# A change to a kernel

A Trainium2 kernel in Tile for eight cores. Each change is traced through the code before it is run; then its result is given, and at the end why.

## The inputs

From the reference program:

~~~python
D_MODEL = 1024
BATCH = 1
SEQ = 512
DEPTH = 2
GRID_W = 64
CTX_LEN = 256
N_MIXERS = 2
N_ATTN_LAYERS = (DEPTH + 1) // 2
N_SSM_LAYERS = DEPTH // 2
HEAD_DIM = 128
N_HEADS = D_MODEL // HEAD_DIM
N_KV_HEADS = 2
KV_REP = N_HEADS // N_KV_HEADS
Q_BLOCK = 128
ROPE_THETA = 10000.0
SSM_GROUP = 16
SSM_GROUPS = D_MODEL // SSM_GROUP
SSM_STATE = 64
STEP_MIN = 1e-3
STEP_MAX = 1e-1
D_FF = 2816
CONV_W = 3
N_MOD = 6
EPS = 1e-6
kernel_name = "hybrid_attn_s5_convffn_dit"
~~~

The reference program's inputs, by name, type and shape, before any split over the cores:

~~~text
x: bfloat16 [1, 512, 1024]
c: bfloat16 [1, 1024]
ctx: bfloat16 [1, 256, 1024]
c_ctx: bfloat16 [1024]
w_mod: bfloat16 [2, 1024, 6144]
b_mod: bfloat16 [2, 6144]
g_pre_mix: bfloat16 [2, 1024]
g_post_mix: bfloat16 [2, 1024]
g_pre_ffn: bfloat16 [2, 1024]
g_post_ffn: bfloat16 [2, 1024]
w_qkv: bfloat16 [1, 1024, 1536]
q_norm_g: bfloat16 [1, 128]
k_norm_g: bfloat16 [1, 128]
w_o: bfloat16 [1, 1024, 1024]
ssm_lambda_re: bfloat16 [1, 2, 64, 64]
ssm_lambda_im: bfloat16 [1, 2, 64, 64]
ssm_log_step: bfloat16 [1, 2, 64]
ssm_b_re: bfloat16 [1, 2, 64, 64, 16]
ssm_b_im: bfloat16 [1, 2, 64, 64, 16]
ssm_c_re: bfloat16 [1, 2, 64, 16, 64]
ssm_c_im: bfloat16 [1, 2, 64, 16, 64]
ssm_d: bfloat16 [1, 1024]
w_glu_a: bfloat16 [1, 1024, 1024]
w_glu_b: bfloat16 [1, 1024, 1024]
w_up: bfloat16 [2, 1024, 5632]
conv_w: bfloat16 [2, 3, 5632]
conv_b: bfloat16 [2, 5632]
w_down: bfloat16 [2, 2816, 1024]
~~~

## The kernel

This version passes the check below. Parts that the changes do not touch are left out, as marked.

~~~python
import math
import numpy as np
import concourse.bass as bass
from concourse import mybir
F32 = mybir.dt.float32
F16 = mybir.dt.float16
BF = mybir.dt.bfloat16
I32 = mybir.dt.int32
ACT = mybir.ActivationFunctionType
ALU = mybir.AluOpType
AX = mybir.AxisListType
GROUPS = [list(range(8))]
CORES = ("core_a", "core_b", "hbm")
EPS = 1e-6
KT = 8
NCTX, NLAT = 32, 64
FW = (128, 128, 96)
CTX, LAT = 0, 1
NS = (NCTX, NLAT)
def input_shard_spec():
    return {
        "c": (None, CORES),
# ... lines 23 to 34 left out
def _consts():
# ... lines 36 to 46 left out
    col = np.tile(np.arange(64, dtype=np.float32), 8)
# ... lines 48 to 54 left out
    c32 = np.concatenate([np.tile(pf[None], (64, 1)), np.tile(pb[None], (64, 1))]).astype(np.float32)
    return np.ascontiguousarray(c16), np.ascontiguousarray(c32)
class K:
    def __init__(self, tc, ins, out):
        self.tc, self.nc, self.ins, self.out = tc, tc.nc, ins, out
        self.uid = 0
        self.ut = {}
        self.pl, self.uid_mm = None, 0
        self.L = None
    def sync(self, inst, other):
        self.tc.add_manual_dep(
            inst.ins, other.ins.name,
            mybir.DependencyInfo(mybir.DependencyClass.Sync, mybir.DependencyReason.DATA), reason="gate")
    def table(self, name):
        self.nc.scalar.preload_act_table_set(name)
    def act(self, out, in_, func, **kw):
        return self.nc.scalar.activation(out, in_, func, **kw)
    def t(self, shape, dt, name, tag=None, pool=None, **kw):
        self.uid += 1
        pool = pool or self.sb
        return pool.tile(shape, dt, name=f"{name}_{self.uid}", tag=tag or f"{name}_{self.uid}", **kw)
    def rt(self, shape, dt, tag, pool=None):
        self.uid += 1
        return (pool or self.rot_pool).tile(shape, dt, name=f"{tag}_{self.uid}", tag=tag, bufs=2)
    def e2(self, shape, dt):
        self.uid += 1
        return self.E.tile(shape, dt, name=f"e2_{self.uid}", tag="e2", bufs=4)
    def ps(self):
        self.uid += 1
        if self.pl is not None and self.uid_mm % 7 >= 3:
            p = self.pl.tile([128, 512], F32, name=f"mx_{self.uid}", tag="mx", bufs=4)
        else:
            p = self.pp.tile([128, 512], F32, name=f"mm_{self.uid}", tag="mm", bufs=3)
        self.uid_mm += 1
        return p
    def ps2(self):
        self.uid += 1
        return self.pe.tile([128, 1024], F32, name=f"pair_{self.uid}", tag="pair", bufs=2)
    def psx(self):
        self.uid += 1
        return self.pp.tile([128, 512], F32, name=f"pre_{self.uid}", tag="pre", bufs=1)
    def psk(self):
        return self.ps()
    def coll(self, out, in_, kind, pat):
        with self.tc.collective(replica_groups=GROUPS, shared_outs=[out], sems=1) as cc:
            (r,) = cc.sems
            i = cc.remote_dma_broadcast_einops(out, in_, remote_sem=r, **{kind: pat})
            cc.wait_inc(r, i, acquire=[out])
    def block(self, outs):
        return self.tc.collective(replica_groups=GROUPS, shared_outs=outs, sems=len(outs))
    def send(self, cc, i, out, in_, kind):
        pat = {"repeat": "R p f -> S p R f", "rearrange": "R p S f -> S p R f"}[kind]
        n = cc.remote_dma_broadcast_einops(out, in_, remote_sem=cc.sems[i], **{kind: pat})
        cc.wait_inc(cc.sems[i], n, acquire=[out])
    def warm(self, n):
        p = self.psx()
        for _ in range(n):
            self.nc.tensor.matmul(p[:], lhsT=self.ones[:], rhs=self.wtile[:], start=True, stop=True)
    def allgather(self, out, in_):
        self.coll(out, in_, "repeat", "R p f -> S p R f")
    def alltoall(self, out, in_):
        self.coll(out, in_, "rearrange", "R p S f -> S p R f")
    def evac(self, i, out, in_):
        if i % 2 == 0:
            return self.nc.vector.tensor_copy(out, in_)
        return self.act(out, in_, ACT.Identity)
    def run(self):
        tc, nc = self.tc, self.nc
        E = mybir.EngineType
        with tc.sbuf_pool(name="sb", bufs=1) as self.sb, tc.sbuf_pool(name="rot", bufs=2) as self.rot_pool, \
                tc.psum_pool(name="pp", bufs=1) as self.pp, \
                tc.manual_schedule(engines={E.PE, E.DVE, E.Activation, E.SP, E.Pool}):
          with tc.sbuf_pool(name="early", bufs=1) as self.E, tc.psum_pool(name="pe", bufs=1) as self.pe:
            self.setup()
            self.entry()
            self.qkv()
            V, P = nc.vector, nc.gpsimd
            next(self.bc)
            next(self.bc)
            self.turn_weights(0, 0)
            next(self.bc)
            self.weights_sum(1)
            self.products(P, (2,))
            self.wo(LAT)
            bl = self.boundary(LAT, self.pwo[LAT], self.PM[0, 0], self.G[0, 1], self.S[0, 1], 0)
            self.drain(self.bc)
            self.gather_h(CTX)
            next(bl)
            self.turn_weights(0, 1)
            next(bl)
            self.turn_weights(1, 0)
            self.conv_cols()
            self.mod_gemv(1, 0, 6, self.wm1)
            next(bl)
            self.mod_copy()
            self.warm(3)
            self.drain(bl)
            self.warm(2)
            self.gather_h(LAT)
            self.mod_gather()
            self.turn_weights(1, 1)
            self.products(P, (3,))
            self.table("silu_and_others")
          with tc.sbuf_pool(name="late", bufs=1, reuse_waits="tile") as self.L, \
                  tc.psum_pool(name="pl", bufs=1, reuse_waits="tile") as self.pl:
            self.U = self.t([64, 8, 16, 16], F16, "U", pool=self.L)
            P.memset(self.U[:].rearrange("p a b c -> p (a b c)"), 0.0)
            self.drain(self.ffn_up(0, CTX))
            up = self.ffn_up(0, LAT)
            next(up)
            self.drain(self.ffn_down(0, CTX))
            self.mod_finish()
            self.drain(up)
            self.table("natural_log_exp_and_others")
            down = self.ffn_down(0, LAT)
            next(down)
            self.kernel(0, 0)
            self.kernel(1, 0)
            self.drain(down)
            ec = self.ffn_end(0, CTX)
            next(ec)
            next(ec)
            self.weights_sum(2)
            next(ec)
            self.kernel(2, 0)
            next(ec)
            self.kernel(3)
            self.drain(ec)
            el = self.ffn_end(0, LAT)
            next(el)
            next(el)
# ... lines 186 to 203 left out
            self.warm(10)
            self.drain(self.ffn_up(1, LAT))
            self.table("natural_log_exp_and_others")
            self.drain(self.ffn_down(1, LAT))
            self.warm(5)
            self.drain(self.ffn_end(1, LAT))
    def drain(self, g):
        for _ in g:
            pass
    def load(self, out, in_, gate=None, eng=None):
        d = (eng or self.nc.sync).dma_start(out=out, in_=in_)
        if gate is not None:
            self.sync(d, gate)
        return d
    def setup(self):
        nc, ins, t = self.nc, self.ins, self.t
        self.pid = pid = nc.sync.partition_id()
        n16, n32 = _consts()
        k16, k32 = nc.inline_tensor(n16, name="k16"), nc.inline_tensor(n32, name="k32")
        self.H = H = (slice(0, 64), slice(64, 128))
        aq, gq = nc.scalar, nc.gpsimd
        self.ones = t([128, 128], BF, "ones")
        nc.vector.memset(self.ones[:], 1.0)
# ... lines 227 to 231 left out
        self.cvec = t([128, 2], BF, "cvec")
        self.load(self.cvec[:, 0:1], ins["c_ctx"].rearrange("(p f) -> p f", f=1), eng=aq)
        self.load(self.cvec[:, 1:2], ins["c"].rearrange("o (p f) -> p (o f)", f=1), eng=aq)
        wm0 = self.wm0 = t([128, 6144], BF, "wm0", tag="wm")
        self.load(wm0[:, 0:2048], ins["w_mod"][0][:, 0:2048])
        self.lst = t([128, 8], BF, "lst")
        self.lam = t([128, 2, 8], BF, "lam")
        self.c32 = t([128, n32.shape[1]], F32, "c32", pool=self.E)
        for d in range(2):
            for i, nm in enumerate(("ssm_lambda_im", "ssm_lambda_re")):
                self.load(self.lam[H[d], 1 - i, :], ins[nm][0][d].rearrange("g n -> n g"), eng=gq)
        for d in range(2):
            self.load(self.lst[H[d], :], ins["ssm_log_step"][0][d:d + 1, :].to_broadcast([64, 8]), eng=aq)
# ... lines 245 to 259 left out
        self.rope = t([128, 1024], F16, "rope", pool=self.E)
# ... lines 261 to 263 left out
    def columns_mm(self):
        nc = self.nc
        p = self.pcol = self.ps2()
        nc.tensor.matmul(p[:, 0:96], lhsT=self.vr1[:], rhs=self.ident[0:96, 0:96], start=True, stop=True)
        nc.tensor.matmul(p[:, 128:195], lhsT=self.vr2[:], rhs=self.ident[0:67, 0:67], start=True, stop=True)
    def columns_copy(self):
        nc, t, p = self.nc, self.t, self.pcol
        self.bT = t([128, 2, 6, 8], F32, "bT")
        self.act(self.bT[:].rearrange("p l m k -> p (l m k)"), p[:, 0:96], ACT.Identity)
        self.gT = t([128, 67], F32, "gT")
        self.act(self.gT[:], p[:, 128:195], ACT.Identity)
        self.gq = t([128, 2], F32, "gq")
        nc.vector.tensor_scalar(self.gq[:, 0:1], self.gT[:, 64:65], 128 ** -0.5, None, ALU.mult)
        nc.vector.tensor_copy(self.gq[:, 1:2], self.gT[:, 65:66])
        self.gd = self.gT[:, 66:67]
    def g(self, kind, l):
        o = 16 * kind + 8 * l
        return self.gT[:, o:o + 8]
    def load_qk(self, gate):
        ins, t, pid = self.ins, self.t, self.pid
        self.wqkv = t([128, KT, 3, 128], BF, "wqkv", pool=self.E)
        wq = ins["w_qkv"][0].rearrange("(k p) n -> p k n", p=128)
        kv = (pid // 4) * 128
        for i, o in ((1, kv + 1024), (0, pid * 128)):
            self.load(self.wqkv[:, :, i, :], wq[:, :, bass.ds(o, 128)], gate)
        for i in range(2):
            for d in range(2):
                self.load(self.crow[:, i, d, :], ins[("ssm_c_re", "ssm_c_im")[i]][0][d].rearrange("g c n -> (g c) n"), gate)
    def load_raw(self):
        for i in range(2):
            for d in range(2):
                self.load(self.raw[self.H[d], i], self.ins[("ssm_b_re", "ssm_b_im")[i]][0][d].rearrange("g n c -> n g c"), eng=self.nc.gpsimd)
    def bulk(self, gate):
        nc, ins, t, pid, H = self.nc, self.ins, self.t, self.pid, self.H
# ... lines 298 to 307 left out
        self.wm1 = self.t([128, 6144], BF, "wm1", tag="wm")
# ... lines 309 to 315 left out
    def load_ffn(self, l, gate):
        ins, t, pid = self.ins, self.t, self.pid
        wu = t([128, KT, 2, 352], BF, "wu", tag="wu")
        src = ins["w_up"][l].rearrange("(k p) n -> p k n", p=128)
        for h in (1, 0):
            self.load(wu[:, :, h, :], src[:, :, bass.ds(pid * 352 + 2816 * h, 352)], gate)
        wd = t([128, 3, 1024], BF, "wd", tag="wd")
        self.load(wd[:, 0:2, :], ins["w_down"][l][0:256, :].rearrange("(k p) n -> p k n", p=128), gate)
        self.load(wd[0:96, 2, :], ins["w_down"][l][256:352, :], gate)
        self.wu.append(wu)
        self.wd.append(wd)
    def conv_cols(self):
        nc = self.nc
        self.cv = self.t([128, 48], F32, "cv")
        p = self.psx()
        nc.tensor.matmul(p[:, 0:48], lhsT=self.vr3[:], rhs=self.ident[0:48, 0:48], start=True, stop=True)
        nc.vector.tensor_copy(self.cv[:], p[:, 0:48])
    def entry(self):
        nc, t, H = self.nc, self.t, self.H
        V = nc.vector
# ... lines 336 to 345 left out
        W = t([128, 3, 8], F32, "ssw", pool=self.E)
# ... lines 347 to 381 left out
        for s in range(2):
            n = NS[s]
            a = self.rt([128, KT * n], F16, "zm%d" % n)
            V.tensor_tensor(a[:].rearrange("p (k n) -> p k n", n=n), px[s][:, 0:KT * n].rearrange("p (k n) -> p k n", n=n), rbs[s][:].unsqueeze(1).to_broadcast([128, KT, n]), ALU.mult)
            xr.append(a)
            if s == 0:
                V.tensor_scalar(k, f0, 12582912.0, 12582912.0, ALU.add, ALU.subtract)
        V.tensor_sub(f0, f0, k)
        self.columns_copy()
        self.x = [t([128, KT * n], F32, "x0", tag="x%d" % s, bufs=2) for s, n in enumerate(NS)]
        self.act(mag[:], mag[:], ACT.Exp)
        self.table("silu_and_others")
        for s in range(2):
            self.act(self.x[s][:], px[s][:, 0:KT * NS[s]], ACT.Identity)
        self.mod_finish()
        G, S = self.G[0, 0], self.S[0, 0]
        self.ev = [t([128, 8, KT * n], F16, "ev", tag="ev%d" % s) for s, n in enumerate(NS)]
        with self.block([self.ev[0][:], self.ev[1][:]]) as cc:
            for s in range(2):
                n = NS[s]
                v3 = lambda a: a.rearrange("p (k n) -> p k n", n=n)
                bk = lambda a: a[:, s, :].unsqueeze(2).to_broadcast([128, KT, n])
                h = t([128, KT, n], F16, "h", tag="h%d" % s, bufs=2)
                V.tensor_tensor(v3(xr[s][:]), v3(xr[s][:]), bk(G), ALU.mult)
                V.tensor_tensor(h[:], v3(xr[s][:]), bk(S), ALU.add)
                self.send(cc, s, self.ev[s][:], h[:].rearrange("p k n -> p (k n)"), "repeat")
        inside = 2 * math.pi * (1.0 - 4e-7)
        self.act(f1, f0, ACT.Abs)
        self.act(f0, f0, ACT.Sin, scale=inside)
        self.act(f1, f1, ACT.Sin, scale=-inside, bias=self.eps[:, 2:3])
        self.table("natural_log_exp_and_others")
        self.pole_powers()
    def mod_gemv(self, l, m0, m1, wm):
        nc = self.nc
        p = self.psx()
        pv = p[:, 0:(m1 - m0) * 16].rearrange("p (c s) -> p c s", s=2)
        for c in range((m1 - m0) * 8):
            o = (m0 * 8 + c) * 128
            nc.tensor.matmul(pv[:, c, :], lhsT=wm[:, o:o + 128], rhs=self.silu[:], start=True, stop=True)
        self.pend = (l, m0, m1, pv)
    def mod_copy(self):
        l, m0, m1, pv = self.pend
        mine = self.t([128, 2, (m1 - m0) * 8], F32, "modp")
        cp = self.nc.vector.tensor_copy(mine[:], pv.rearrange("p c s -> p s c"))
        self.pend = (l, m0, m1, mine)
        return cp
    def mod_gather(self):
        l, m0, m1, mine = self.pend
        every = self.t([128, 8, 2 * (m1 - m0) * 8], F32, "mode", tag="mode")
        self.allgather(every[:], mine[:].rearrange("p s c -> p (s c)"))
        self.pend = (l, m0, m1, every)
    def mod_send(self):
        cp = self.mod_copy()
        self.mod_gather()
        return cp
    def mod_finish(self):
        nc, t = self.nc, self.t
# ... lines 439 to 445 left out
            self.pre_vec(l, 0)
        if m0 <= 4 < m1:
            self.pre_vec(l, 1)
        for i, m in ((0, 2), (1, 5)):
            if m0 <= m < m1:
                pm = self.PM[l, i] = t([128, 2, 8], F32, "PM")
                for s in range(2):
                    nc.vector.tensor_mul(pm[:, s], self.modT[:, l, s, m, :], self.g(1 + 2 * i, l))
    def pre_vec(self, l, i):
        nc = self.nc
        g = self.G[l, i] = self.t([128, 2, 8], F32, "G")
        for s in range(2):
            nc.vector.scalar_tensor_tensor(g[:, s], self.modT[:, l, s, 3 * i + 1, :], 1.0, self.g(2 * i, l), ALU.add, ALU.mult)
        self.S[l, i] = self.modT[:, l, :, 3 * i, :]
    def rsqrt(self, out, in_, scale, eps=0):
        P = in_.shape[0]
        w = in_.shape[1]
        ln = self.e2([P, w], F32) if w >= 256 else self.rt([P, w], F32, "ln%d" % w)
        self.act(ln[:], in_, ACT.Ln, scale=scale, bias=self.eps[0:P, eps:eps + 1])
        return self.act(out, ln[:], ACT.Exp, scale=-0.5)
    def qkv(self):
        nc, t = self.nc, self.t
        self.qT, self.kT = [None, None], [None, None]
        self.v = t([128, 6, 128], BF, "v", pool=self.E)
        def proj(s, which, p):
            n = NS[s]
            ev = self.ev[s][:].rearrange("p r (k n) -> p r k n", n=n)
            for k in range(KT):
                i = nc.tensor.matmul(p[:, 0:8 * n].rearrange("p (r n) -> p r n", n=n), lhsT=self.wqkv[:, k, which, :], rhs=ev[:, :, k, :], start=(k == 0), stop=(k == KT - 1))
            return i
        vt = t([128, 768], BF, "vt", pool=self.E)
        def values(s):
            p = self.ps()
            proj(s, 2, p)
            o, w = (0, 256) if s == CTX else (256, 512)
            self.act(vt[:, o:o + w], p[:, 0:w], ACT.Identity)
        def turn_values(a, b):
            if True:
                p = self.ps()
                for j in range(a, b):
                    nc.tensor.matmul(p[:, 128 * (j - a):128 * (j - a) + 128], lhsT=vt[:, 128 * j:128 * j + 128], rhs=self.ident, start=True, stop=True)
                self.evac(1 if a else 0, self.v[:, a:b, :].rearrange("p a b -> p (a b)"), p[:, 0:128 * (b - a)])
        def square(p):
            sq = self.rt([128, 512], BF, "sq", self.E)
            self.act(sq[:], p, ACT.Square)
            return sq
        def stat(sq):
            p2 = self.ps()
            nc.tensor.matmul(p2[:], lhsT=self.ones[:], rhs=sq[:], start=True, stop=True)
            rb = self.e2([128, 512], F32)
            self.rsqrt(rb[:], p2[:], 1.0 / 128)
            return rb
        def norm(p, which, rb, N):
            qn = t([128, N], F16, "qn", pool=self.E)
            nc.vector.scalar_tensor_tensor(qn[:], p, self.gq[:, which:which + 1], rb, ALU.mult, ALU.mult)
            return qn
        def rope(qn):
            p3 = self.ps()
            nc.tensor.matmul(p3[:], lhsT=self.rotm, rhs=qn[:], start=True, stop=True)
            a = self.rt([128, 512], F16, "ra", self.E)
            b = self.rt([128, 512], F16, "rbb", self.E)
            nc.vector.tensor_mul(a[:], qn[:], self.cos)
            nc.vector.tensor_mul(b[:], p3[:], self.sin)
            q = t([128, 512], F16, "qr", pool=self.E)
            nc.vector.tensor_add(q[:], a[:], b[:])
            return q
        def diag(m):
            nc.vector.reciprocal(m[:, 2:3], m[:, 1:2])
            dg = self.rt([128, 128], F16, "dgp", self.E)
            nc.vector.tensor_scalar(dg[:], self.ident, m[:, 2:3], None, ALU.mult)
            return dg
        def soften(pr, m, p):
            self.act(pr, p, ACT.Exp, bias=m[:, 0:1], accum_out=m[:, 1:2])
        send = [t([128, 8, n], BF, "os", pool=self.E) for n in NS]
        self.orecv = [t([128, 8, n], BF, "or") for n in NS]
        pc = self.ps()
        self.bulk(proj(CTX, 1, pc[:, 0:256]))
        proj(CTX, 0, pc[:, 256:512])
        sc = square(pc[:, 0:512])
        pl = [self.ps2(), self.ps2()]
        proj(LAT, 1, pl[0][:, 0:512])
        rc = stat(sc)
        sk = square(pl[0][:, 0:512])
        self.kT[CTX] = norm(pc[:, 0:256], 1, rc[:, 0:256], 256)
        self.qT[CTX] = norm(pc[:, 256:512], 0, rc[:, 256:512], 256)
        values(CTX)
        rk = stat(sk)
        self.output_matrix()
        proj(LAT, 0, pl[1][:, 0:512])
        psc = self.psx()
        mc = [self.rt([128, 3], F32, "mx", self.E) for _ in range(2)]
        cs = [slice(256 * i, 256 * i + 256) for i in range(2)]
        prc = t([128, 512], F16, "prc", pool=self.E)
        for i in range(2):
            nc.tensor.matmul(psc[:, cs[i]], lhsT=self.qT[CTX][:, 128 * i:128 * i + 128], rhs=self.kT[CTX][:], start=True, stop=True)
        turn_values(0, 2)
        sq = square(pl[1][:, 0:512])
        kn = norm(pl[0][:, 0:512], 1, rk[:], 512)
        self.kT[LAT] = rope(kn)
        for i in range(2):
            nc.vector.tensor_reduce(mc[i][:, 0:1], psc[:, cs[i]], axis=AX.X, op=ALU.max, negate=True)
        rq = stat(sq)
        for i in range(2):
            soften(prc[:, cs[i]], mc[i], psc[:, cs[i]])
        values(LAT)
        qn = norm(pl[1][:, 0:512], 0, rq[:], 512)
        self.qT[LAT] = rope(qn)
        dc = [diag(m) for m in mc]
        p = self.ps()
        for i in range(4):
            nc.tensor.matmul(p[:, 128 * i:128 * i + 128], lhsT=prc[:, 128 * i:128 * i + 128], rhs=dc[i // 2][:], start=True, stop=True)
        pTc = t([128, 4, 128], F16, "pTc", pool=self.E)
        self.act(pTc[:].rearrange("p a b -> p (a b)"), p[:], ACT.Identity)
        turn_values(2, 6)
        self.input_matrix()
        self.products(nc.gpsimd, (0, 1))
        ms, prs, pts, sp = {}, {}, {}, {}
        def scores(i):
            q = self.qT[LAT][:, 128 * i:128 * i + 128]
            p = sp[i] = self.ps2()
            nc.tensor.matmul(p[:, 256:512], lhsT=q, rhs=self.kT[CTX][:], start=True, stop=True)
            nc.tensor.matmul(p[:, 512:1024], lhsT=q, rhs=self.kT[LAT][:], start=True, stop=True)
        def peak(i):
            m = ms[i] = self.rt([128, 3], F32, "mx", self.E)
            nc.vector.tensor_reduce(m[:, 0:1], sp[i][:, 256:1024], axis=AX.X, op=ALU.max, negate=True)
        def turn(i, dg):
            pts[i] = [self.ps(), self.ps()]
            for j in range(6):
                nc.tensor.matmul(pts[i][j // 3][:, 128 * (j % 3):128 * (j % 3) + 128], lhsT=prs[i][:, 128 * j:128 * j + 128], rhs=dg[:], start=True, stop=True)
        def mix_ctx():
            p = self.psx()
            for i in range(2):
                for kt in range(2):
                    nc.tensor.matmul(p[:, 128 * i:128 * i + 128], lhsT=self.v[:, kt, :], rhs=pTc[:, 2 * i + kt, :], start=(kt == 0), stop=(kt == 1))
            self.act(send[CTX][:].rearrange("p a b -> p (a b)"), p[:, 0:256], ACT.Identity)
            self.alltoall(self.orecv[CTX][:], send[CTX][:])
        def copy_out(i, j):
            if i not in pTs:
                pTs[i] = self.rt([128, 6, 128], F16, "pT", self.E)
            self.evac(j, pTs[i][:, 3 * j:3 * j + 3, :].rearrange("p a b -> p (a b)"), pts[i][j][:, 0:384])
        def mix(i):
            p = po[i] = self.psx()
            for kt in range(6):
                nc.tensor.matmul(p[:, 0:128], lhsT=self.v[:, kt, :], rhs=pTs[i][:, kt, :], start=(kt == 0), stop=(kt == 5))
        def leave(i):
            self.act(send[LAT][:, 2 * i:2 * i + 2, :].rearrange("p a b -> p (a b)"), po[i][:, 0:128], ACT.Identity)
        pTs, po = {}, {}
        scores(0)
        scores(1)
        peak(0)
        mix_ctx()
        self.mod_gemv(0, 2, 6, self.wm0)
        for i in range(6):
            if i < 4:
                pr = prs[i] = self.rt([128, 768], F16, "pr", self.E)
                soften(pr[:], ms[i], sp[i][:, 256:1024])
            if 1 <= i < 5:
                copy_out(i - 1, 1)
            if i >= 2:
                leave(i - 2)
            if i < 3:
                peak(i + 1)
            if i < 4:
                dg = diag(ms[i])
            if 1 <= i < 5:
                copy_out(i - 1, 0)
            if i == 0:
                self.load(self.wm1[:], self.ins["w_mod"][1], self.mod_send())
            if i < 2:
                scores(i + 2)
            if i < 4:
                turn(i, dg)
            if 1 <= i < 5:
                mix(i - 1)
            if i == 3:
                self.pwo = [None, None]
                pc = self.ps()
                self.wo(CTX, pc, 0)
        self.alltoall(self.orecv[LAT][:], send[LAT][:])
        self.wo(CTX, pc, 1)
        self.mod_finish()
        self.weights_sum(0)
        self.bc = self.boundary(CTX, self.pwo[CTX], self.PM[0, 0], self.G[0, 1], self.S[0, 1], 0)
    def wo(self, s, p=None, half=None):
        nc = self.nc
        n = NS[s]
        p = p or self.ps()
        for m in range(8) if half is None else range(4 * half, 4 * half + 4):
            for k in range(KT):
                nc.tensor.matmul(p[:, m * n:(m + 1) * n], lhsT=self.wo_w[:, k, 128 * m:128 * m + 128], rhs=self.orecv[s][:, k, :], start=(k == 0), stop=(k == KT - 1))
        self.pwo[s] = p[:, 0:8 * n]
    def stat(self, sq, n, eps=0):
        nc = self.nc
        p = self.ps()
        for k in range(KT):
            nc.tensor.matmul(p[:, 0:n], lhsT=self.ones[:], rhs=sq[:, k * n:(k + 1) * n], start=(k == 0), stop=(k == KT - 1))
        rb = self.rt([128, n], BF, "rstd%d" % n)
        self.rsqrt(rb[:], p[:, 0:n], 1.0 / 1024, eps)
        return rb
    def boundary(self, s, z, PM, G, S, eps):
        nc, t = self.nc, self.t
        n = NS[s]
        v3 = lambda a: a.rearrange("p (k n) -> p k n", n=n)
        bk = lambda a: a[:, s, :].unsqueeze(2).to_broadcast([128, KT, n])
        bt = lambda a: a.unsqueeze(1).to_broadcast([128, KT, n])
        sq = self.rt([128, KT * n], BF, "bsq%d" % n)
        self.act(sq[:], z, ACT.Square)
        zm = self.rt([128, KT * n], BF, "zm%d" % n)
        nc.vector.tensor_tensor(v3(zm[:]), v3(z), bk(PM), ALU.mult)
        yield 1
        rb = self.stat(sq, n, eps)
        yield 1
        nc.vector.tensor_tensor(v3(zm[:]), v3(zm[:]), bt(rb[:]), ALU.mult)
        xn = t([128, KT * n], F32, "xn", tag="x%d" % s, bufs=2)
        nc.vector.tensor_add(xn[:], self.x[s][:], zm[:])
        self.x[s] = xn
        sq2 = self.rt([128, KT * n], BF, "bsq%d" % n)
        self.act(sq2[:], xn[:], ACT.Square)
        yield 1
        xg = self.rt([128, KT * n], BF, "zm%d" % n)
        nc.vector.tensor_tensor(v3(xg[:]), v3(xn[:]), bk(G), ALU.mult)
        rb2 = self.stat(sq2, n)
        nc.vector.tensor_tensor(v3(xg[:]), v3(xg[:]), bt(rb2[:]), ALU.mult)
        self.h = t([128, KT, n], F16, "h", tag="h%d" % s, bufs=2)
        nc.vector.tensor_tensor(self.h[:], v3(xg[:]), bk(S), ALU.add)
    def gather_h(self, s):
        n = NS[s]
        ev = self.t([128, 8, KT * n], F16, "ev", tag="ev%d" % s)
        self.allgather(ev[:], self.h[:].rearrange("p k n -> p (k n)"))
        self.ev[s] = ev
    def ffn_up(self, l, s):
        nc, t = self.nc, self.t
        n = NS[s]
        N = 8 * n
        ev = self.ev[s][:].rearrange("p r (k n) -> p r k n", n=n)
        ut = self.ut[s] = t([128, 3, N], BF, "ut", tag="ut%d" % s)
        todo = []
        def gate(ft, ys):
            w = FW[ft]
            eng = nc.gpsimd if s == LAT and ft == 0 else nc.vector
            sl = self.rt([128, N], F32, "sl")
            self.act(sl[0:w], ys[0][0:w], ACT.Silu)
            eng.tensor_mul(ut[0:w, ft, :], sl[0:w], ys[1][0:w])
        for ft in range(3):
            w = FW[ft]
            ys = []
            for h in (1, 0):
                p = self.ps()
                for k in range(KT):
                    mm = nc.tensor.matmul(p[0:w, 0:N].rearrange("p (r n) -> p r n", n=n), lhsT=self.wu[l][:, k, h, 128 * ft:128 * ft + w], rhs=ev[:, :, k, :], start=(k == 0), stop=(k == KT - 1))
                    if l == 0 and s == LAT and ft == 0 and h == 1 and k == 0:
                        self.late_loads(mm)
                col = lambda tap: self.cv[0:w, 24 * h + 8 * ft + tap:24 * h + 8 * ft + tap + 1]
                y = self.rt([128, N], F32, "y%d" % h)
                self.act(y[0:w], p[0:w, 0:N], ACT.Identity, scale=col(3 * l + 1), bias=col(6 + l))
                nc.vector.scalar_tensor_tensor(y[0:w, 1:N], p[0:w, 0:N - 1], col(3 * l), y[0:w, 1:N], ALU.mult, ALU.add)
                nc.vector.scalar_tensor_tensor(y[0:w, 0:N - 1], p[0:w, 1:N], col(3 * l + 2), y[0:w, 0:N - 1], ALU.mult, ALU.add)
                ys.append(y)
                if ft and h == 1:
                    gate(ft - 1, prev)
# ... lines 706 to 709 left out
    def late_loads(self, gate):
        ins, t = self.ins, self.t
        self.wg = []
        for nm in ("w_glu_b", "w_glu_a"):
            w = t([128, 8, 1024], BF, "wg", **(dict(tag="w16") if nm == "w_glu_a" else dict(pool=self.L)))
            src = ins[nm][0].rearrange("(k p) n -> p k n", p=128)
            for h in range(2):
                self.load(w[:, 4 * h:4 * h + 4], src[:, 4 * h:4 * h + 4], gate)
            self.wg.insert(0, w)
    def ffn_down(self, l, s):
        nc, t = self.nc, self.t
        n = NS[s]
        N = 8 * n
# ... lines 723 to 725 left out
        def mm(m, fts):
            if m not in p:
                p[m] = self.ps()
            for ft in fts:
                w = FW[ft]
                nc.tensor.matmul(p[m][:, 0:N], lhsT=self.wd[l][0:w, ft, 128 * m:128 * m + 128], rhs=self.ut[s][0:w, ft, :], start=(ft == 0), stop=(ft == 2))
            if 2 in fts:
                self.evac(1 if s == CTX else m + 1, snd[m // 4][:, :, m % 4, :], p[m][:, 0:N].rearrange("p (r n) -> p r n", n=n))
# ... lines 734 to 749 left out
    def ffn_end(self, l, s):
# ... lines 751 to 756 left out
        if l == 0:
            if s == CTX:
                self.u = []
            yield 0
            yield from self.boundary(s, p[:, 0:8 * n], self.PM[0, 1], self.G[1, 0], self.S[1, 0], 0)
            u = t([128, 8, n], F16, "u", pool=self.L)
            self.alltoall(u[:], self.h[:])
            self.u.append(u)
            return
        v3 = lambda a: a.rearrange("p (k n) -> p k n", n=n)
        z = p[:, 0:8 * n]
        sq = self.rt([128, KT * n], BF, "bsq%d" % n)
        self.act(sq[:], z, ACT.Square)
        zm = self.rt([128, KT * n], BF, "zm%d" % n)
        nc.vector.tensor_tensor(v3(zm[:]), v3(z), self.PM[1, 1][:, s, :].unsqueeze(2).to_broadcast([128, KT, n]), ALU.mult)
        rb = self.stat(sq, n)
        xb = self.rt([128, KT * n], BF, "bsq%d" % n)
        allx = [t([64, 8, 512], BF, "allx", tag=tg) for tg in ("w16", "wm")]
        out = self.out[0].rearrange("(r t) d -> t r d", r=8)
        with self.block([a[:] for a in allx]) as cc:
            for half in range(2):
                h = slice(256 * half, 256 * half + 256)
                nc.vector.tensor_tensor(v3(zm[:, h]), v3(zm[:, h]), rb[:].unsqueeze(1).to_broadcast([128, 4, n]), ALU.mult)
                nc.vector.tensor_add(xb[:, h], self.x[s][:, h], zm[:, h])
                p = self.ps()
                for k in range(4):
                    kk = 4 * half + k
                    nc.tensor.matmul(p[0:64, 128 * k:128 * k + 128], lhsT=xb[:, kk * n:(kk + 1) * n], rhs=self.ident, start=True, stop=True)
                fin = self.rt([64, 512], BF, "sl")
                self.evac(1, fin[:], p[0:64, :])
# ... lines 787 to 789 left out
    def reduce_turns(self, out, in_, w, m=1.0):
        V = self.nc.vector
        k = self.t([128, w], F32, "pk", pool=self.E)[:]
        if m == 1.0:
            V.tensor_scalar(k, in_, 12582912.0, 12582912.0, ALU.add, ALU.subtract)
        else:
            V.tensor_scalar(k, in_, m, 12582912.0, ALU.mult, ALU.add)
            V.tensor_scalar(k, k, 12582912.0, None, ALU.subtract)
        V.scalar_tensor_tensor(out, in_, m, k, ALU.mult, ALU.subtract)
    def pole_powers(self):
        nc, t, H = self.nc, self.t, self.H
        V = nc.vector
        PW = self.PW = t([128, 2, 8, 34], F32, "PW")
        V.tensor_mul(PW[:, 0], self.mag[:], self.ang[:, 1, :, 0:34])
        V.tensor_mul(PW[:, 1], self.mag[:], self.ang[:, 0, :, 0:34])
        f = self.f = t([128, 8, 8], F32, "ff")
        a_re, a_im, den, nr, fr, fi, t1, t2 = (f[:, i] for i in range(8))
        for d in range(2):
            V.tensor_copy(f[H[d], 0:2], PW[H[d], :, :, (1, 16)[d]])
        lre, lim = self.lam[:, 0], self.lam[:, 1]
        V.tensor_mul(t1, lre, lre)
# ... lines 811 to 817 left out
        V.tensor_add(fr, t1, t2)
        V.tensor_mul(t1, nr, lim)
        V.tensor_mul(fr, fr, den)
        V.tensor_sub(fi, fi, t1)
        V.tensor_mul(fi, fi, den)
    def input_matrix(self):
        t, raw, H = self.t, self.raw, self.H
        V = self.nc.vector
        bx = self.rt([128, 2, 2, 8, 16], F32, "y0")
        BX = self.BX = t([128, 2, 2, 8, 16], F16, "BX")
        for i in range(2):
            for r in range(2):
                V.tensor_tensor(bx[:, i, r], raw[:, r], self.f[:, 4 + i].unsqueeze(2).to_broadcast([128, 8, 16]), ALU.mult)
        V.tensor_sub(BX[:, 0, 0], bx[:, 0, 0], bx[:, 1, 1])
        V.tensor_add(BX[:, 0, 1], bx[:, 0, 1], bx[:, 1, 0])
        V.tensor_copy(BX[:, 1, 1], BX[:, 0, 0])
        V.tensor_scalar(BX[:, 1, 0], BX[:, 0, 1], -1.0, None, ALU.mult)
        BZ = self.BZ = t([128, 2, 2, 8, 16], F16, "BZ")
        V.memset(BZ[:], 0.0)
        for d in range(2):
            V.tensor_copy(BZ[H[d], d], BX[H[d], 0])
    def output_matrix(self):
        nc = self.nc
        CX = self.CX = self.t([128, 2, 2, 8, 16], F16, "CX")
        p = self.ps()
        for r in range(2):
            nc.tensor.matmul(p[:, 128 * r:128 * r + 128], lhsT=self.crow[:, r].rearrange("p a b -> p (a b)"), rhs=self.ident, start=True, stop=True)
        for (i, r), q, sg in (((0, 0), 0, 1.0), ((0, 1), 1, -1.0), ((1, 0), 1, -1.0), ((1, 1), 0, -1.0)):
            nc.vector.tensor_scalar(CX[:, i, r].rearrange("p a b -> p (a b)"), p[:, 128 * q:128 * q + 128], sg, None, ALU.mult)
        self.Kall = self.t([16, 8, 496], F16, "Kall")
        self.Wc = self.t([128, 2, 8, 18, 16], F16, "Wc")
        self.WT = self.t([128, 2, 8, 2, 128], F16, "WT")
        self.q = {}
    def products(self, eng, chunks, which=range(4)):
        for b in chunks:
            gs = slice(2 * b, 2 * b + 2)
            for w in which:
                X, r = (self.CX, self.BX)[w // 2], w % 2
                a, n = ((0, 18), (18, 16))[w // 2]
                self.q[b, w] = []
                for i in range(2):
                    q = self.t([128, 2, 18, 16], F16, "q", tag="q", bufs=16)
                    eng.tensor_tensor(q[:, :, 0:n], X[:, i, r][:, gs, :].unsqueeze(2).to_broadcast([128, 2, n, 16]), self.PW[:, i, gs, a:a + n].unsqueeze(3).to_broadcast([128, 2, n, 16]), ALU.mult)
                    self.q[b, w].append(q)
    def weights_sum(self, b):
        for r in range(2):
            q = self.q[b, r]
            self.nc.vector.tensor_tensor(self.Wc[:, r, 2 * b:2 * b + 2], q[0][:], q[1][:], ALU.add)
    def turn_weights(self, b, r):
        p = self.psk()
        q = self.q[b, 2 + r]
        for g in range(2):
            for h in range(2):
                for i in range(2):
                    self.nc.tensor.matmul(p[:, 128 * (2 * g + h):128 * (2 * g + h) + 128], lhsT=q[i][:, g, 8 * h:8 * h + 8, :].rearrange("p a b -> p (a b)"), rhs=self.ident, start=(i == 0), stop=(i == 1))
        self.act(self.WT[:, r, 2 * b:2 * b + 2].rearrange("p a b c -> p (a b c)"), p[:], ACT.Identity)
    def kernel(self, g, e=1):
        p = self.psk()
        for lo, hi, terms in ((0, 240, ((1, 32),)), (240, 256, ((1, 272), (0, 0))), (256, 496, ((0, 16),))):
            mm = [(d, o, r) for d, o in terms for r in range(2)]
            for i, (d, o, r) in enumerate(mm):
                self.nc.tensor.matmul(p[0:16, lo:hi], lhsT=self.BZ[:, d, r, g, :], rhs=self.Wc[:, r, g].rearrange("p a b -> p (a b)")[:, o:o + hi - lo], start=(i == 0), stop=(i == len(mm) - 1))
        self.evac(1 - e, self.Kall[:, g, :], p[0:16, 0:496])
    def scan_coefficients(self):
        V, H = self.nc.vector, self.H
        D0 = self.D0 = self.t([128, 2, 2, 4, 48], F32, "D0")
        for d, i in ((0, 16), (1, 1)):
            for r in range(2):
                for b in range(2):
                    V.tensor_copy(D0[H[d], b, r], self.mag[H[d], 4 * b:4 * b + 4, i:i + 1].to_broadcast([64, 4, 48]))
        V.memset(D0[:].rearrange("p a b c d -> p (a b c) d")[:, :, 0:1], 0.0)
    def toeplitz(self):
        M = self.M = self.t([128, 8, 512], F16, "ev", tag="ev1")[:].rearrange("p a (b c) -> p (a b c)", b=2).rearrange("p (h g c) -> p h g c", h=2, g=8)
        for j in range(16):
            self.load(M[(j % 8) * 16:(j % 8) * 16 + 16, j // 8], self.Kall[:, :, (15 - j) * 16:(15 - j) * 16 + 256])
    def ssm(self):
        nc, t, H = self.nc, self.t, self.H
        V = nc.vector
        uc, ul = (u[:].rearrange("p a b -> p (a b)") for u in self.u)
        U = self.U
        e = 0
        for u, q in ((uc, slice(0, 16)), (ul, slice(32, 64))):
            u3 = u.rearrange("p (q j) -> p q j", j=16)
            for jb in range(4):
                p = self.ps()
                for jj in range(4):
                    last = nc.tensor.matmul(p[q, 128 * jj:128 * jj + 128], lhsT=u3[:, :, 4 * jb + jj], rhs=self.ident, start=True, stop=True)
                self.evac(e, U[q, :, 4 * jb:4 * jb + 4, :].rearrange("p g j c -> p j g c"), p[q].rearrange("p (j g c) -> p j g c", g=8, c=16))
                e += 1
        self.load_ffn(1, last)
        ub = t([128, 8, 2, 96], F16, "ub", tag="dr1", bufs=2, pool=self.L)
        for gb in range(4):
            p = self.ps()
            for gg in range(2):
                for h in range(2):
                    i = 2 * gg + h
                    nc.tensor.matmul(p[:, 96 * i:96 * i + 96], lhsT=U[:, 2 * gb + gg, 8 * h:8 * h + 8, :].rearrange("p a b -> p (a b)"), rhs=self.perm[0:64, :], start=True, stop=True)
            self.evac(gb, ub[:, 2 * gb:2 * gb + 2].rearrange("p a b c -> p (a b c)"), p[:, 0:384])
        Y = t([32, 16, 8, 16], BF, "Y", tag="ds", bufs=2, pool=self.L)
        St = t([128, 2, 8, 32], F16, "St", pool=self.L)
        pv = []
        for b in range(2):
            p = self.ps()
            for r in range(2):
                for g in range(4):
                    for d in range(2):
                        for h in range(2):
                            o = 192 * r + 48 * g
                            nc.tensor.matmul(p[H[d], o:o + 48], lhsT=self.WT[:, r, 4 * b + g, h, 64 * d:64 * d + 64], rhs=ub[:, 4 * b + g, h, 48 * d:48 * d + 48], start=(h == 0), stop=(h == 1))
            pv.append(p)
        po = [self.ps() for _ in range(4)]
        out = lambda g: po[g // 2][0:32, 256 * (g % 2):256 * (g % 2) + 256]
        for g in range(8):
# ... lines 931 to 934 left out
        P = nc.gpsimd
        def unturn(E, b, v):
            gs = slice(4 * b, 4 * b + 4)
            ga, gb, gg = (self.rt([128, 2, 4, 48], F32, tg) for tg in ("y0", "y1", "sl"))
            rot = lambda a: a[:, gs].unsqueeze(1).to_broadcast([128, 2, 4, 48])
            E.tensor_tensor(ga[:], v, rot(self.C_rot), ALU.mult)
            E.tensor_tensor(gb[:], v, rot(self.S_rot), ALU.mult)
            E.tensor_tensor(gg[:, 0], ga[:, 0], gb[:, 1], ALU.add)
            E.tensor_tensor(gg[:, 1], ga[:, 1], gb[:, 0], ALU.subtract)
            return gg
        def scan(b, gg):
            hs[b] = self.rt([128, 2, 4, 48], F32, "hs", self.L)
            V.tensor_tensor_scan(fl(hs[b][:]), fl(self.D0[:, b]), fl(gg[:]), 0.0, ALU.mult, ALU.add)
        def turned(b, E):
            gs = slice(4 * b, 4 * b + 4)
            ha, hb = (self.rt([128, 2, 4, 32], F32, "h%d" % i, self.L) for i in range(2))
            for r in (1, 0):
                E.tensor_tensor(hb[:, r], hs[b][:, r, :, 15:47], self.S_rot[:, gs, 15:47], ALU.mult)
                V.tensor_tensor(ha[:, 1 - r], hs[b][:, 1 - r, :, 15:47], self.C_rot[:, gs, 15:47], ALU.mult)
            return ha, hb
        def states(b, ha, hb):
            gs = slice(4 * b, 4 * b + 4)
            for r, op in ((0, ALU.subtract), (1, ALU.add)):
                for d in range(2):
                    o = St[H[d], r, gs, :] if d == 0 else St[H[d], r, gs, ::-1]
                    V.tensor_tensor(o, ha[H[d], r], hb[H[d], 1 - r], op)
        def finish(b):
            for g in range(4 * b, 4 * b + 4):
                for r in range(2):
                    nc.tensor.matmul(out(g), lhsT=St[:, r, g, :], rhs=self.Wc[:, r, g, 1:17, :].rearrange("p a b -> p (a b)"), start=False, stop=(r == 1 and g % 2 == 1))
            for i in range(2):
                g = 4 * b + 2 * i
                self.evac(i, Y[:, :, g:g + 2, :].rearrange("p j g c -> p g j c"), po[2 * b + i][0:32, :].rearrange("p (g j c) -> p g j c", g=2, c=16))
# ... lines 968 to 982 left out
        py = self.ps()
# ... lines 984 to 987 left out
        gs = self.rt([128, 8, 64], BF, "bsq64")
# ... lines 989 to 1011 left out
    def glu_end(self):
        self.drain(self.boundary(LAT, self.z2[:], self.PM[1, 0], self.G[1, 1], self.S[1, 1], 1))
        self.gather_h(LAT)
def kernel(tc, ins, outs):
    K(tc, ins, outs[0]).run()
~~~

## The check

Each version is built for the chip and then run in the instruction-level simulator with its race detector on. The run must end, and the outputs must be finite and agree with the reference within bounds. A version can fail by a data race, a semaphore race, a deadlock, NaN or inf, wrong values, a read of memory that it has not written, or a refusal by the build. The simulator fills memory that was never written with NaN and refuses most reads of bytes that still belong to an earlier tile. Tile gives a tile its slot at its first write; tiles of one tag take their slots in the order in which the code first writes them, while other ready work may be reordered; a deadlock over slots is found when the kernel is built.

## Change 1, to the kernel above

~~~diff
--- before.py
+++ after.py
@@ -134,7 +134,7 @@
             self.turn_weights(0, 0)
             next(self.bc)
             self.weights_sum(1)
-            self.products(P, (2,))
+            self.pool_products(4)
             self.wo(LAT)
             bl = self.boundary(LAT, self.pwo[LAT], self.PM[0, 0], self.G[0, 1], self.S[0, 1], 0)
             self.drain(self.bc)
@@ -153,7 +153,7 @@
             self.gather_h(LAT)
             self.mod_gather()
             self.turn_weights(1, 1)
-            self.products(P, (3,))
+            self.pool_products(4)
             self.table("silu_and_others")
           with tc.sbuf_pool(name="late", bufs=1, reuse_waits="tile") as self.L, \
                   tc.psum_pool(name="pl", bufs=1, reuse_waits="tile") as self.pl:
@@ -467,10 +467,10 @@
         nc, t = self.nc, self.t
         self.qT, self.kT = [None, None], [None, None]
         self.v = t([128, 6, 128], BF, "v", pool=self.E)
-        def proj(s, which, p):
+        def proj(s, which, p, ks=range(KT)):
             n = NS[s]
             ev = self.ev[s][:].rearrange("p r (k n) -> p r k n", n=n)
-            for k in range(KT):
+            for k in ks:
                 i = nc.tensor.matmul(p[:, 0:8 * n].rearrange("p (r n) -> p r n", n=n), lhsT=self.wqkv[:, k, which, :], rhs=ev[:, :, k, :], start=(k == 0), stop=(k == KT - 1))
             return i
         vt = t([128, 768], BF, "vt", pool=self.E)
@@ -524,41 +524,38 @@
         sc = square(pc[:, 0:512])
         pl = [self.ps2(), self.ps2()]
         proj(LAT, 1, pl[0][:, 0:512])
+        sk = square(pl[0][:, 0:512])
         rc = stat(sc)
-        sk = square(pl[0][:, 0:512])
+        self.output_matrix()
+        self.input_matrix()
+        self.todo = [(b, w) for b in range(4) for w in range(4)]
+        self.pool_products(4)
+        proj(LAT, 0, pl[1][:, 0:512], range(0, 4))
+        rk = stat(sk)
+        proj(LAT, 0, pl[1][:, 0:512], range(4, 8))
         self.kT[CTX] = norm(pc[:, 0:256], 1, rc[:, 0:256], 256)
         self.qT[CTX] = norm(pc[:, 256:512], 0, rc[:, 256:512], 256)
-        values(CTX)
-        rk = stat(sk)
-        self.output_matrix()
-        proj(LAT, 0, pl[1][:, 0:512])
+        sq = square(pl[1][:, 0:512])
+        kn = norm(pl[0][:, 0:512], 1, rk[:], 512)
+        rq = stat(sq)
+        self.kT[LAT] = rope(kn)
         psc = self.psx()
-        mc = [self.rt([128, 3], F32, "mx", self.E) for _ in range(2)]
+        mc = [self.rt([128, 3], F32, "mxc", self.E) for _ in range(2)]
         cs = [slice(256 * i, 256 * i + 256) for i in range(2)]
         prc = t([128, 512], F16, "prc", pool=self.E)
         for i in range(2):
             nc.tensor.matmul(psc[:, cs[i]], lhsT=self.qT[CTX][:, 128 * i:128 * i + 128], rhs=self.kT[CTX][:], start=True, stop=True)
-        turn_values(0, 2)
-        sq = square(pl[1][:, 0:512])
-        kn = norm(pl[0][:, 0:512], 1, rk[:], 512)
-        self.kT[LAT] = rope(kn)
+        qn = norm(pl[1][:, 0:512], 0, rq[:], 512)
+        values(CTX)
+        pv = self.ps()
+        proj(LAT, 2, pv, range(0, 4))
+        self.qT[LAT] = rope(qn)
+        proj(LAT, 2, pv, range(4, 8))
+        self.act(vt[:, 256:768], pv[:], ACT.Identity)
         for i in range(2):
             nc.vector.tensor_reduce(mc[i][:, 0:1], psc[:, cs[i]], axis=AX.X, op=ALU.max, negate=True)
-        rq = stat(sq)
         for i in range(2):
             soften(prc[:, cs[i]], mc[i], psc[:, cs[i]])
-        values(LAT)
-        qn = norm(pl[1][:, 0:512], 0, rq[:], 512)
-        self.qT[LAT] = rope(qn)
-        dc = [diag(m) for m in mc]
-        p = self.ps()
-        for i in range(4):
-            nc.tensor.matmul(p[:, 128 * i:128 * i + 128], lhsT=prc[:, 128 * i:128 * i + 128], rhs=dc[i // 2][:], start=True, stop=True)
-        pTc = t([128, 4, 128], F16, "pTc", pool=self.E)
-        self.act(pTc[:].rearrange("p a b -> p (a b)"), p[:], ACT.Identity)
-        turn_values(2, 6)
-        self.input_matrix()
-        self.products(nc.gpsimd, (0, 1))
         ms, prs, pts, sp = {}, {}, {}, {}
         def scores(i):
             q = self.qT[LAT][:, 128 * i:128 * i + 128]
@@ -572,7 +569,14 @@
             pts[i] = [self.ps(), self.ps()]
             for j in range(6):
                 nc.tensor.matmul(pts[i][j // 3][:, 128 * (j % 3):128 * (j % 3) + 128], lhsT=prs[i][:, 128 * j:128 * j + 128], rhs=dg[:], start=True, stop=True)
-        def mix_ctx():
+        def turn_ctx():
+            p = self.ps()
+            for i in range(4):
+                nc.tensor.matmul(p[:, 128 * i:128 * i + 128], lhsT=prc[:, 128 * i:128 * i + 128], rhs=dc[i // 2][:], start=True, stop=True)
+            pTc = t([128, 4, 128], F16, "pTc", pool=self.E)
+            self.act(pTc[:].rearrange("p a b -> p (a b)"), p[:], ACT.Identity)
+            return pTc
+        def mix_ctx(pTc):
             p = self.psx()
             for i in range(2):
                 for kt in range(2):
@@ -591,14 +595,17 @@
             self.act(send[LAT][:, 2 * i:2 * i + 2, :].rearrange("p a b -> p (a b)"), po[i][:, 0:128], ACT.Identity)
         pTs, po = {}, {}
         scores(0)
+        peak(0)
         scores(1)
-        peak(0)
-        mix_ctx()
-        self.mod_gemv(0, 2, 6, self.wm0)
+        dc = [diag(m) for m in mc]
+        turn_values(0, 2)
+        turn_values(2, 6)
         for i in range(6):
             if i < 4:
                 pr = prs[i] = self.rt([128, 768], F16, "pr", self.E)
                 soften(pr[:], ms[i], sp[i][:, 256:1024])
+            if i == 0:
+                pTc = turn_ctx()
             if 1 <= i < 5:
                 copy_out(i - 1, 1)
             if i >= 2:
@@ -609,12 +616,18 @@
                 dg = diag(ms[i])
             if 1 <= i < 5:
                 copy_out(i - 1, 0)
+            if i == 1:
+                self.load(self.wm1[:], self.ins["w_mod"][1], self.mod_send())
             if i == 0:
-                self.load(self.wm1[:], self.ins["w_mod"][1], self.mod_send())
+                self.pool_products(2)
+                mix_ctx(pTc)
+                self.mod_gemv(0, 2, 6, self.wm0)
             if i < 2:
                 scores(i + 2)
             if i < 4:
                 turn(i, dg)
+            if i == 1:
+                self.pool_products(2)
             if 1 <= i < 5:
                 mix(i - 1)
             if i == 3:
@@ -839,7 +852,7 @@
     def output_matrix(self):
         nc = self.nc
         CX = self.CX = self.t([128, 2, 2, 8, 16], F16, "CX")
-        p = self.ps()
+        p = self.psx()
         for r in range(2):
             nc.tensor.matmul(p[:, 128 * r:128 * r + 128], lhsT=self.crow[:, r].rearrange("p a b -> p (a b)"), rhs=self.ident, start=True, stop=True)
         for (i, r), q, sg in (((0, 0), 0, 1.0), ((0, 1), 1, -1.0), ((1, 0), 1, -1.0), ((1, 1), 0, -1.0)):
@@ -848,17 +861,18 @@
         self.Wc = self.t([128, 2, 8, 18, 16], F16, "Wc")
         self.WT = self.t([128, 2, 8, 2, 128], F16, "WT")
         self.q = {}
-    def products(self, eng, chunks, which=range(4)):
-        for b in chunks:
-            gs = slice(2 * b, 2 * b + 2)
-            for w in which:
-                X, r = (self.CX, self.BX)[w // 2], w % 2
-                a, n = ((0, 18), (18, 16))[w // 2]
-                self.q[b, w] = []
-                for i in range(2):
-                    q = self.t([128, 2, 18, 16], F16, "q", tag="q", bufs=16)
-                    eng.tensor_tensor(q[:, :, 0:n], X[:, i, r][:, gs, :].unsqueeze(2).to_broadcast([128, 2, n, 16]), self.PW[:, i, gs, a:a + n].unsqueeze(3).to_broadcast([128, 2, n, 16]), ALU.mult)
-                    self.q[b, w].append(q)
+    def products(self, eng, b, w):
+        gs = slice(2 * b, 2 * b + 2)
+        X, r = self.CX if w < 2 else self.BX, w % 2
+        a, n = ((0, 18), (18, 16))[w // 2]
+        self.q[b, w] = []
+        for i in range(2):
+            q = self.t([128, 2, 18, 16], F16, "q", tag="q", bufs=16)
+            eng.tensor_tensor(q[:, :, 0:n], X[:, i, r][:, gs, :].unsqueeze(2).to_broadcast([128, 2, n, 16]), self.PW[:, i, gs, a:a + n].unsqueeze(3).to_broadcast([128, 2, n, 16]), ALU.mult)
+            self.q[b, w].append(q)
+    def pool_products(self, n):
+        for _ in range(n):
+            self.products(self.nc.gpsimd, *self.todo.pop(0))
     def weights_sum(self, b):
         for r in range(2):
             q = self.q[b, r]
~~~

### Trace

1. The hunks in order.
- `run`, two places: `products(P, (2,))` and `products(P, (3,))` become `pool_products(4)`; tag `q`.
- `proj` gains `ks`, a sub-range of the eight k steps.
- The qkv front: `sk` moves ahead of `stat(sc)`; `output_matrix`, `input_matrix` and four products move up; `proj(LAT, 0)` and the LAT values projection are split in halves; the norms, ropes and `psc` scores are reordered; `mc` gets tag `mxc`. Tags `mm` (3), `pre` (1), `pair` (2), `e2` (4), `sq` (2).
- `turn_ctx` takes over the context transpose, and `mix_ctx` takes `pTc`.
- The loop: `dc` and both `turn_values` precede it; `turn_ctx`, `mix_ctx` and `mod_gemv` run at i = 0, `mod_send` and the `wm1` load at i = 1; products are split 2 + 2.
- `output_matrix` uses `psx` instead of `ps`; `products` handles one (b, w), and `pool_products` pops `todo`.

2. Basis for order. All five engines are in `manual_schedule`, taken here to mean that each engine's queue follows code order. A slot wait is then harmless if every access of the earlier tenant stands earlier in the code. Each tag is tested that way.

3. Are the product counts complete? `todo` holds 16 pairs, b outer and w inner. The pops are 4, then 2 at i = 0, 2 at i = 1, and 4 and 4 in `run`: 16. `X, r = self.CX if w < 2 else self.BX, w % 2` parses as (conditional, w % 2), as intended. The first four pops give `q[0, 0..3]`, the loop gives `q[1, 0..3]`, and `run` gives b = 2 and b = 3. `weights_sum(0)` follows the loop, while `turn_weights(0, 0)` and `weights_sum(1)` come in `run`; every key exists by then. `self.q = {}` is set in `output_matrix`, before the first pop.

4. Does tag `q` (16 slots) cycle? Tiles 0-15 are b = 0 and b = 1. Tiles 16-23 need eight slots; `weights_sum(0)`, `turn_weights(0, 0)` and `weights_sum(1)`, which free ten (four, two and four), stand before `pool_products(4)` in the code. Pool may wait on them for VectorE and PE. Is PE held by Pool? From there to `turn_weights(0, 1)` PE has `wo(LAT)`, the boundary statistics and the turn, needing `orecv[LAT]` (sent earlier), DVE and ACT results and `q[0, 3]` (made in the first pop). None waits for tiles 16-23, and no Pool instruction visible between them feeds PE before the turn. The tile sequence b, w, i is also what the old loop produced. No cycle is visible.

5. Are the early operands written? `CX` comes from `crow` through `output_matrix`, `BX` from `raw` and `self.f` through `input_matrix`, and `PW` from `pole_powers`, the last call in `entry`. Both matrices precede the first pop. `load_qk` writes `crow` and `load_raw` writes `raw`; their call sites are among the left-out lines of `entry`. `entry` is called before both readers. The products run on Pool with SBUF operands only, which is legal: the Trainium skill's PSUM page bars GpSimd from PSUM alone.

6. `mm`, three slots, in first-write order: pc, stat(sc), stat(sk), stat(sq), rope k, values(CTX), pv, rope q, turn_values, turn_values, turn_ctx.
- stat(sk) fills the third slot while pc is still live.
- stat(sq) is the fourth: stat(sc)'s Ln and both norms that read pc (`kT[CTX]`, `qT[CTX]`) stand before it.
- rope q is opened while pv is half accumulated. The other two slots belonged to rope k, read by `tensor_mul` earlier, and values(CTX), copied by ACT earlier.
- turn_ctx follows the two evacuations of turn_values.
- turn(0) takes two more; turn(1) needs them after `copy_out(0, 1)` and `copy_out(0, 0)`, both earlier at i = 1.
- At i = 3 turn(3) takes two and the `wo` accumulator the third, which the previous `copy_out`s have freed.

No deadlock here.

7. Does splitting an accumulation lose its bits? `proj(LAT, 0, ..., range(0, 4))` starts only at k = 0, and range(4, 8) stops only at k = 7. Between them stands `stat(sk)` in another tile; for pv it is rope's matmul in another tile. The Trainium skill's PSUM page limits a `first_mm` clear to its own bank and quadrants, and two live tiles never share a bank, so the partial sums survive. `pl[1][:, 0:512]` is one bank of the pair.

8. `pre`, one slot: `output_matrix` (read by four `tensor_scalar`), then psc (read by two reduces and two `soften`), `mix_ctx` (read by ACT), `mod_gemv`, `mix(0)`. The tempting fault is `mod_gemv` at i = 0 with its copy only at i = 1. In i = 0 no other `psx` follows, because `mix` needs i >= 1. At i = 1, `mod_send` stands before `mix(i - 1)`. So the copy precedes the next tenant, and `self.pend` is not overwritten between.

9. `pair`: scores(0) follows both reads of pl[0] (`sk`, `kn`), and scores(1) follows `sq` and `qn`. scores(2) at i = 0 follows peak(0) and soften(0); scores(3) at i = 1 follows peak(1) (at i = 0) and soften(1). Moving peak(0) ahead of scores(1) only reorders two different tiles.

10. `e2`, four slots, each stat writing ln then rb: rc uses two, rk two, and rq two of these again. rc's rb is read by the `kT[CTX]` and `qT[CTX]` norms; those stand before `rq = stat(sq)`. Had they remained behind it, ACT and DVE would have locked, but they do not. `sq`: the third square reuses sc's slot after stat(sc).

11. `dgp`, two slots: `dc` takes both before the loop, and `diag(ms[0])` needs dc[0] released. Its reader is `turn_ctx`, called at i = 0 before `dg = diag(ms[i])`. diag(ms[1]) needs dc[1], also read in `turn_ctx`. `mx`: peak(i + 1) reuses the slot of ms[i - 1], whose `diag` stood one trip earlier. `mc` lives under `mxc`, so peak(0) preceding `dc` does not ask for a slot that `diag(m)` still needs. The added space is two three-column tiles.

12. Are values read before they exist? `vt[:, 0:256]` is written by values(CTX) and 256:768 by the pv copy (512 columns), both before `turn_values`, whose results precede `mix_ctx`. `prc` and the sums in `mc` precede `dc`. `turn_ctx` uses `dc` through its closure after assignment. `pTc` is passed at i = 0.

13. `wm1` shares tag `wm` with `wm0`. `mod_gemv(0, 2, 6, self.wm0)` is at i = 0, and the load at i = 1 is gated by the copy of its product, so every read of `wm0` is ordered before it. The collectives keep their order: context alltoall, modulation gather, latent alltoall. The Pool work placed before the context send depends on no later message.

14. Weighing. Reordering never asks a queue for a release standing behind it in a way that closes a loop; pops, keys and accumulation flags agree. The riskiest new access is `mix(0)` into the single `pre` slot after the delayed modulation product, closed by `mod_send()` standing ahead of `mix(i - 1)` at i = 1; next is the third `dgp` tile, closed by `pTc = turn_ctx()` before `diag`. What remains is the unseen placement of the `raw` and `crow` loads. The forecast is a pass.

Verdict before the run: it passes the check (chance of passing: 88 in 100).

### Result

The version passed the check.

## Why change 1 passed

A near version deadlocked:

~~~text
concourse.bass_interp.DeadlockException: Deadlock detected!
Tile mx_118_543 (needed by I-544, InstTensorReduce from kernel.py::567) is waiting for a slot of tag 'mx' of pool 'early' (bufs=2); all of that tag's slots are held by mx_107_501, mx_108_502.
If the tiles on a line above must be live at the same time, raise bufs= for their tag or give some of them another tag.
Core 0, ins I-548, InstReciprocal from kernel.py::513 deadlocked waiting for instruction I-544, InstTensorReduce from kernel.py::567 to start in instruction I-548
[cut]
~~~

From that version to this one:

~~~diff
--- before.py
+++ after.py
@@ -541,5 +541,5 @@
         self.kT[LAT] = rope(kn)
         psc = self.psx()
-        mc = [self.rt([128, 3], F32, "mx", self.E) for _ in range(2)]
+        mc = [self.rt([128, 3], F32, "mxc", self.E) for _ in range(2)]
         cs = [slice(256 * i, 256 * i + 256) for i in range(2)]
         prc = t([128, 512], F16, "prc", pool=self.E)
~~~

The change moves `peak(0)` ahead of `dc = [diag(m) for m in mc]`. Both run on VectorE in code order under `manual_schedule`. `peak(0)` first writes a new `mx` tile, and `diag(m)` is the last to read the context pair `mc`, after `soften`: `nc.vector.reciprocal(m[:, 2:3], m[:, 1:2])` and then the `tensor_scalar` by `m[:, 2:3]`.

With `mc` under tag `mx`, its two tiles hold both slots (`rt` sets `bufs=2`). `peak(0)` would wait for a release that only the later `diag` calls can give, on the same queue. The near version did just that: `mx_118_543`, needed by the `InstTensorReduce` I-544, waits while `mx_107_501` and `mx_108_502` hold the slots, and the `InstReciprocal` I-548 from `diag` waits for I-544 to start. The versions differ only in the tag of `mc`.

Under `mxc` the context pair has its own two slots, so `peak(0)` and `peak(1)` each find a free `mx` slot. `peak(2)` at i = 1 follows `diag(ms[0])` at i = 0, and `peak(3)` follows `diag(ms[1])`. The kernel before the change could share one tag because `dc` stood before `peak(0)`.

The deciding rule, from the message and the code: under `manual_schedule`, a slot must not wait for a release that stands behind the waiting instruction on its own engine.

On a chip. No chip run of this version is shown, and a pass in the simulator leaves that open.

The trace in hindsight. The forecast was right. Step 11 decided it: "`mc` lives under `mxc`, so peak(0) preceding `dc` does not ask for a slot that `diag(m)` still needs", which is the loop in the near version's message. The conclusions of the steps that carry the verdict hold. In step 10 the aside "Had they remained behind it, ACT and DVE would have locked" is false as it stands: the two context norms stood ahead of `rq = stat(sq)` before the change too, and behind it they would still run on VectorE, needing only `rc` and `pc`.

Step 14 ranked the `pre` slot and the third `dgp` tile as riskiest and left `mxc` out of the weighing, though the near run shows that line to be decisive.

Step 5 rested on left-out lines for the calls of `load_qk` and `load_raw`; step 2 assumed the meaning of `manual_schedule`. The pass settles, for this build and simulator run, the doubt about `raw` and `crow` and the slot cycles of steps 4, 6 and 8 to 11.

To carry over. When a hand-scheduled reorder moves a tile's first write ahead of the last reader of older tiles with the same tag, count that tag's slots at the new place and check that each release it needs stands earlier in the code.
